# A change to a kernel

A Trainium2 kernel in raw Bass. Each change is traced through the code before it is run; then its result is given, and at the end why.

## The inputs

From the reference program:

~~~python
D_MODEL = 1024
BATCH = 1
SEQ = 256
DEPTH = 4
N_MIXERS = 3
N_A = (DEPTH + 2) // 3
N_B = (DEPTH + 1) // 3
N_C = DEPTH // 3
ATTN_GROUPS = ((128, 1), (512, 4), (2048, 16))
N_GROUPS = len(ATTN_GROUPS)
HEADS_PER_GROUP = 16
HEAD_DIM = 64
ROT_DIM = HEAD_DIM // 4
ROPE_THETA = 500000.0
QKV_WIDTH = 3 * N_GROUPS * HEADS_PER_GROUP * HEAD_DIM
ATTN_OUT_WIDTH = HEADS_PER_GROUP * HEAD_DIM
SC_WIDTH = 3
CONF_CONV_WIDTH = 31
FFN_DIM = 2816
FFN_CONV_WIDTH = 3
EPS_RMS = 1e-6
EPS_LN = 1e-5
NEG_INF = -1e30
DEPTH_2 = 1
N_META = 16
A_HEADS = 4
A_DK = 64
A_DV = 2 * A_DK
B_HEADS = 4
B_DQ = 128
B_DC = 256
B_DV = 128
IDX_HEADS = 8
IDX_DIM = 64
IDX_TOPK_MAX = 256
REL_BUCKETS = 32
REL_MAX_DIST = 128
N_BIAS_HEADS = A_HEADS + B_HEADS
D_FF = 2816
Q_BLOCK = 128
EPS = 1e-6
A_SCALE = A_DK ** -0.5
B_SCALE = B_DC ** -0.5
N_IN = sum(IN_SIZES)
IN_SPLITS = [int(v) for v in np.cumsum(IN_SIZES)[:-1]]
D_MIX = A_HEADS * A_DV + B_HEADS * B_DV
_drawn_inputs = setup_inputs
def setup_inputs(seed=0):
    out = dict(first_inputs(seed))
    for name, value in second_inputs(seed + 1).items():
        if name != "x":
            out[name + "_2"] = value
    return out
def setup_inputs(seed=0):
    import zlib
    import numpy as np
    out = dict(_drawn_inputs(seed))
    spreads = {}
    factors = {'cc_b_pw1': 7.819,
     'cc_b_dw': 3.794,
     'cc_ln_b': 7.971,
     'cc_b_pw2': 4.695,
     'rel_bias_2': 5.611,
     'ffn1_norm_2': 8.0,
     'mix_norm_2': 7.46,
     'a_q_norm_2': 8.0,
     'a_k_norm_2': 8.0,
     'a_lambda_q2_2': 26.448,
     'a_lambda_k2_2': 22.84,
     'a_subln_2': 200.0,
     'b_kv_norm_2': 8.0,
     'b_q_norm_2': 8.0,
     'ffn2_norm_2': 23.109,
     'a_lambda_q1_2': 8.0,
     'a_lambda_k1_2': 8.0}
    for name, (base, spread) in spreads.items():
        noise = np.random.default_rng([zlib.crc32(name.encode()), seed]).standard_normal(out[name].shape)
        drawn = base * np.exp(spread * noise) if base else spread * noise
        out[name] = __import__('jax').numpy.asarray(drawn.astype(out[name].dtype))
    for name, factor in factors.items():
        out[name] = (out[name] * factor).astype(out[name].dtype)
    return out
~~~

## The kernel

This version passes the check below. Parts that the changes do not touch are left out, as marked.

~~~python
import math
from contextlib import ExitStack
import numpy as np
import concourse.bass as bass
from concourse import mybir
F32 = mybir.dt.float32
F32R = mybir.dt.float32r
BF16 = mybir.dt.bfloat16
I32 = mybir.dt.int32
ALU = mybir.AluOpType
ACT = mybir.ActivationFunctionType
AX = mybir.AxisListType.X
# ... lines 13 to 15 left out
TW = SEQ + META
D = 1024
# ... lines 18 to 26 left out
SW = 256
# ... lines 28 to 31 left out
BUCKETS = 32
# ... lines 33 to 46 left out
def constants():
# ... lines 48 to 55 left out
    half = BUCKETS // 2
    for i in range(SKEW - 1):
# ... lines 58 to 60 left out
        elif n < half:
            b = n
        else:
            large = np.float32(np.log(np.float32(n) / np.float32(half))) / np.float32(math.log(128 / half))
            b = min(half + int(np.float32(large * np.float32(half))), BUCKETS - 1)
# ... lines 66 to 77 left out
TABLES = {"ffn_in": ACT.Silu, "swiglu": ACT.Silu, "cc_in": ACT.Sigmoid, "qk": ACT.Exp}
FIRST_BY_K = ("qk", "sc_ch", "cc_in", "ffn_in", "swiglu", "z")
class Phase:
    def __init__(self, kind, n, kts, src, c0=META, w=SEQ, gain=0, bias=None, scale=1.0, layer=0, no=0):
        self.kind, self.n, self.kts, self.src = kind, n, kts, src
# ... lines 83 to 85 left out
        self.s0, self.off, self.base, self.before, self.prev, self.nxt = 0, 0, {}, None, None, None
        self.ko = kind in FIRST_BY_K
    def slab(self, j):
        return self.s0 + j - self.off
    def slot(self, j):
        return self.slab(j) % 2
# ... lines 92 to 110 left out
def build(nc, A, out):
# ... lines 112 to 136 left out
    for l in range(DEPTH):
        kind = l % 3
        gain = dict(gain=A["mix_norm_post"][l:l + 1, :])
        phases.append(Phase("prenorm", 0, [], None, gain=col["mix_norm_pre"] + l * KD, c0=META, w=SEQ))
# ... lines 141 to 160 left out
        phases.append(Phase("prenorm", 0, [], None, gain=col["ffn_norm_pre"] + l * KD, c0=META, w=SEQ))
        phases.append(Phase("ffn_in", 11, K8, cols(A["ffn_w_in"][l], (0, FF), (SW, SW)), layer=l))
        phases.append(Phase("out", 1, O22, wide(A["ffn_w_out"][l], O22), gain=A["ffn_norm_post"][l:l + 1, :]))
        phases.append(Phase("postnorm", 0, [], None))
    def swiglu(tag, c0, w):
        phases.append(Phase("prenorm", 0, [], None, gain=col[tag + "_norm_2"], c0=c0, w=w))
        g, u = kmajor(A[tag + "_w_gate_2"][0]), kmajor(A[tag + "_w_up_2"][0])
        phases.append(Phase("swiglu", 11, K8, lambda i, j: (g, u)[j][:, :, bass.ds(i * SW, SW)], c0=c0, w=w))
        phases.append(Phase("add", 2, K22, ffn_out(A[tag + "_w_down_2"][0]), c0=c0, w=w, scale=0.5))
    swiglu("ffn1", 0, TW)
    phases.append(Phase("prenorm", 0, [], None, gain=col["mix_norm_2"], c0=0, w=TW))
# ... lines 172 to 178 left out
    swiglu("ffn2", META, SEQ)
    s = 0
    count = dict(t=0, da=2, db=2, mid=0, pre=0, post=0, tok=0, chn=0, hid=0, hh=0, fm=2, fs=2, tap=0, sc=0)
    previous = None
    streams = []
    for ph in phases:
        ph.s0 = s
        ph.off = int(ph.ko and previous is None and count["post"] > 0)
        ph.base = dict(count)
        ph.before = previous
        s += ph.n * ph.spb - ph.off
# ... lines 190 to 198 left out
        if ph.kind == "prenorm":
            count["pre"] += 1
            count["tok" if previous is None else "chn"] += 1
        if ph.kind == "postnorm":
            count["post"] += 1
        ph.follows = None
        if ph.kind in ("add", "postnorm"):
# ... lines 206 to 210 left out
        if ph.kind in ("ffn_in", "swiglu"):
            count["hid"] += KF
            count["hh"] += KF
        if ph.kind == "ffn_in":
# ... lines 215 to 217 left out
        if ph.kind in ("attention", "sc_b", "cc_mid"):
            count["hid"] += KD
        if ph.kind in ("sc_b", "cc_mid"):
            count["hh"] += KD
        if ph.kind in ("ffn_in", "cc_in", "swiglu", "sc_b"):
            count["sc"] += 4 * ph.n
    norm = None
    for ph, after in zip(phases, phases[1:]):
        ph.follows, after.prior, ph.next = after.kind, ph, after
    for ph in phases:
        norm = ph if ph.kind == "prenorm" else norm
        ph.norm = norm
        if ph.kind == "prenorm":
            ph.dense = ph.next
        if ph.kind == "postnorm":
            ph.dense = ph.next.next
    for prev, ph in zip(streams, streams[1:]):
        prev.nxt, ph.prev = ph, prev
    final = Phase("end", 0, [], None)
    final.base, final.before = count, previous
    n_par_loads = par_loads()
    with ExitStack() as ctx:
        def sb(name, shape, dt=F32):
            return ctx.enter_context(nc.sbuf_tensor(name, shape, dt))
        def sem(name):
            return ctx.enter_context(nc.semaphore(name))
        raw = [sb(f"raw{j}", [P, KD, SW]) for j in range(2)]
        w_hi = [sb(f"w_hi{j}", [P, KD, SW], F32R) for j in range(2)]
        w_lo = [sb(f"w_lo{j}", [P, KD, SW], F32R) for j in range(2)]
# ... lines 247 to 250 left out
        base = nc.sbuf_base
# ... lines 252 to 260 left out
        R_Q = region(48 * SEQ * 4)
# ... lines 262 to 267 left out
        w2_by = {kind: [put(f"w2_{part}_{kind}", [P, KD, SW], at + KD * SW * 4 * part, F32R) for part in range(2)]
                 for kind, at in (("ffn_in", R_M), ("sc_ch", R_M), ("cc_in", R_M), ("qk", R_Q + 8704), ("swiglu", R_Q + 8704))}
# ... lines 270 to 283 left out
        spread = put("spread", [P, 3, P], R_Q + 30 * D + D // 4)
# ... lines 285 to 313 left out
        ident = sb("ident", [P, P])
# ... lines 315 to 332 left out
        lexp = small[:, 18:20]
        sub08 = small[:, 20:21]
        rcol, rcol8 = small[:, 44:47], small[:, 48:51]
        gq8, eps_q = small[:, 52:53], small[:, 53:54]
        hstat = sb("hstat", [P, 30])
        hms = hstat[:, 28:30]
        osum, obias, ostd, orstd = cols1[:, 0:4], cols1[:, 4:6], cols1[:, 6:8], cols1[:, 8:10]
        hsum, hbias, hstd, rtok = cols1[:, 10:15], cols1[:, 15:17], cols1[:, 17:20], cols1[:, 20:23]
        relb = small[0:BUCKETS + 1, 32:40]
        iwq = sb("iwq", [P, 16])
        mark = sb("mark", [P, 27])
        warm = sb("warm", [P, 64])
        mstat = sb("mstat", [P, 56])
        top8 = sb("top8", [P, 16])
        ps = ctx.enter_context(nc.psum_tensor("ps", [P, 8, 512], F32))
# ... lines 348 to 354 stand in the diff
        par_landed, par_landed_pool = sem("par_landed"), sem("par_landed_pool")
        pos_landed, lam_landed, rel_landed = sem("pos_landed"), sem("lam_landed"), sem("rel_landed")
        consts_cast, par_turned, par_ready = sem("consts_cast"), sem("par_turned"), sem("par_ready")
        start_set, chain, lam_exp, cc_silu = sem("start_set"), sem("chain"), sem("lam_exp"), sem("cc_silu")
        relw_ready, rel_done, skew_ready, skew_stored, bias_landed = (
            sem("relw_ready"), sem("rel_done"), sem("skew_ready"), [sem(f"skew_stored{j}") for j in range(2)],
            sem("bias_landed"))
        trig_ready, lprod_ready, lam_done, lam_ready = (
            sem("trig_ready"), sem("lprod_ready"), sem("lam_done"), sem("lam_ready"))
        arg_ready = sem("arg_ready")
        sq_ready, sum_done, std_ready, rpre_ready, ahi_ready, a_ready = (
            sem("sq_ready"), sem("sum_done"), sem("std_ready"), sem("rpre_ready"), sem("ahi_ready"), sem("a_ready"))
        h_ready, osq_ready, obias_ready, hT_ready = sem("h_ready"), sem("osq_ready"), sem("obias_ready"), sem("hT_ready")
        scaled, rcol_done, rcol_ready, square_ready = (
            sem("scaled"), sem("rcol_done"), sem("rcol_ready"), sem("square_ready"))
        post_std, post_rstd, out_gained, turned = sem("post_std"), sem("post_rstd"), sem("out_gained"), sem("turned")
        hsq_ready, hst_ready, hag_ready, hms_ready, hstd_ready, rtok_ready = (
            sem("hsq_ready"), sem("hst_ready"), sem("hag_ready"), sem("hms_ready"), sem("hstd_ready"), sem("rtok_ready"))
        spread_ready, row_done, row_ready = sem("spread_ready"), sem("row_done"), sem("row_ready")
# ... lines 374 to 406 left out
        def bodies(eng, n, body, ko=False):
            lo = 1 if ko else 0
            if ko:
                body(0, False)
            if n > lo + 1:
                with eng.Fori(lo, n - 1) as i:
                    body(i, False)
            body(n - 1, True)
        def slot_free(eng, ph, i, j):
# ... lines 416 to 418 left out
            if ph.off and isinstance(i, int) and (i, j) in ((0, 1), (1, 0)):
# ... lines 420 to 438 left out
        def first_slab_from(ph):
            return {"attention": 1, "cc_mid": 1, "sc_b": 3, "ffn_in": 6}[ph.prior.kind]
# ... lines 441 to 458 left out
        def slab_view(t, ph, j, slot):
            if ph.kind in ("out", "v"):
                return wide_view(t[slot], ph.kts[j])
            if ph.kind == "ckv" and j == 1:
                return t[slot][:, :, 0:72]
            return t[slot][:, 0:ph.kts[j], :]
# ... lines 465 to 492 left out
        def gn_squares(act, n):
            for k, src in enumerate(norms[n][0]):
                slot = tiles_before[n] + k
                if slot >= KD:
                    owner = max(m for m in range(len(norms)) if tiles_before[m] <= slot - KD)
                    act.wait_ge(gn_sum, owner + 1)
                act.activation(work[:, slot % KD, 0:src.shape[-1]], src, ACT.Square).then_inc(gn_sq, 1)
# ... lines 500 to 548 left out
        def load_table(act, func):
            loaded[0] += 1
            act.activation(warm[:, loaded[0]:loaded[0] + 1], ident[:, 0:1], func)
# ... lines 552 to 615 left out
        def mix2_vector(dve, B, link):
# ... lines 617 to 646 left out
            def weigh(n):
# ... lines 648 to 650 left out
                if n < 8:
# ... lines 652 to 655 left out
                    dve.tensor_scalar(diag2[b][0], ident[:], s2_rinv[b][:, 0:1], None, ALU.mult)
                    dve.wait_ge(s2_part, n + 1)
                    dve.tensor_scalar(diag2[b][1], ident[:], s2_lam[b], -1.0, ALU.mult, ALU.mult).then_inc(s2_prob, 1)
# ... lines 659 to 667 left out
            def low_a(u):
# ... lines 669 to 671 left out
                dve.scalar_tensor_tensor(out=hid_lo[:, head, cols_q], in0=ps[:, 1 + 2 * (u % 2), 0:P], scalar=sub08,
                                         in1=hid_hi[:, head, cols_q].bitcast(F32), op0=ALU.mult, op1=ALU.subtract
                                         ).then_inc(oa_lo, 1)
            def low_b(n):
# ... lines 676 to 678 left out
                dve.tensor_tensor(hid_lo[:, 4 + head, cols_q], ps[:, 7, 0:P], hid_hi[:, 4 + head, cols_q].bitcast(F32),
                                  ALU.subtract).then_inc(ob_lo, 1)
# ... lines 681 to 730 left out
        def mix2_tensor(pe, B):
# ... lines 732 to 749 left out
            for k, (k0, kn) in enumerate(KT):
                for c in range(2):
                    mm = pe.transpose(ps[0:kn, (4, 5, 7)[k], c * P:(c + 1) * P], z[:, 16 + c, k0:k0 + kn], ident[:])
# ... lines 753 to 755 left out
            def scores(n):
# ... lines 757 to 760 left out
                if n < 8:
                    for m in range(2):
                        pe.matmul(ps[:, 2 * b + m, 0:w], ident[:], rel2[:, head, TW - w:TW], start=True, stop=False,
# ... lines 764 to 774 left out
            def turn(n):
# ... lines 776 to 778 left out
                for k, (k0, kn) in enumerate(KT[:2 + q]):
# ... lines 780 to 783 left out
                    else:
                        mm = pe.transpose(o, expd[b][0][:, k0:k0 + kn], ident[:])
# ... lines 786 to 814 left out
            def turn_a(u):
# ... lines 816 to 818 left out
                pe.transpose(ps[:, 1 + 2 * (u % 2), 0:P], o_tok[:, u, :], ident[:]).then_inc(oa_turned, 1)
# ... lines 820 to 835 left out
        def load_params(eng, share, landed):
            row, n = 0, 0
            for name, rows in param_rows():
                src = A[name]
                pieces = []
                if name in ("a_q_norm_2", "a_k_norm_2"):
                    for half in range(2):
                        pieces.append((p_stage[row % P:row % P + 1, row // P, half * HD:(half + 1) * HD], src))
# ... lines 844 to 859 left out
        def _(sp):
            xv = A["x"][0].rearrange("(t p) d -> p t d", p=P)
            sp.dma_start(ident[:], A["const"][:, C_IDENT:C_IDENT + P]).then_inc(ident_landed, 16)
            for t in range(2):
                sp.dma_start(h_tok[:, t, :], xv[:, t, :]).then_inc(x_landed, 16)
            cst = A["const"]
            sp.dma_start(blk64[:], cst[:, C_BLK:C_BLK + P]).then_inc(const_landed, 16)
            sp.dma_start(freq, cst[:, C_FREQ:C_FREQ + 2]).then_inc(const_landed, 16)
            sp.dma_start(mask_f[:], cst[:, C_MASK:C_MASK + 1024]).then_inc(const_landed, 16)
            sp.dma_start(pos_i[:], A["positions"].to_broadcast([P, SEQ])).then_inc(pos_landed, 16)
            for k, name in enumerate(("a_lambda_q1_2", "a_lambda_q2_2", "a_lambda_k1_2", "a_lambda_k2_2")):
                sp.dma_start(lvec[:, k:k + 1], A[name].rearrange("a d -> d a")).then_inc(lam_landed, 16)
            load_params(sp, 0, par_landed)
            sp.wait_ge(start_set, 1)
            sp.dma_start(relb[0:BUCKETS, :], A["rel_bias_2"]).then_inc(rel_landed, 16)
            for ph in phases:
                if not ph.n:
                    continue
                if ph.kind == "ckv":
                    sp.wait_ge(skew_stored[0], 16)
                    sp.wait_ge(skew_stored[1], 16)
                    sp.wait_ge(tile_done, ph.prior.base["t"])
                    skew = bass.AP(scratch.tensor, P - 1, [[N_BIAS * SKEW - 1, P], [SKEW, N_BIAS], [1, TW]])
                    sp.dma_start(rel2, skew).then_inc(bias_landed, 16)
                    sp.dma_start(tmp2[:, 0, :], A["const"][:, C_CAUSAL:C_CAUSAL + TW]).then_inc(bias_landed, 16)
                    sp.dma_start(uk[:], A["b_w_uk_2"][0].rearrange("h d c -> d h c")).then_inc(u_landed, 16)
                    sp.dma_start(uv[:], A["b_w_uv_2"][0].rearrange("h (c p) d -> p (h c) d", p=P)).then_inc(u_landed, 16)
                if ph.prev is rel_phase:
                    sp.wait_ge(hid_ready, rel_phase.base["hid"])
                    sp.dma_start(hot[:, 0:SKEW - 1], A["const"][0:BUCKETS + 1, C_HOT:C_HOT + SKEW - 1]
                                 ).then_inc(hot_landed, 16)
                def load(i, j, first=False):
                    src = ph.src(i, j)
                    if not first:
                        sp.wait_ge(lo_ready, i * ph.spb + (ph.slab(j) - 1))
                    sp.dma_start(slab_view(raw, ph, j, ph.slot(j)), src).then_inc(raw_landed[ph.slot(j)], 16)
# ... lines 896 to 901 stand in the diff
                if ph.kind == "out":
                    if ph.bias is not None:
                        sp.wait_ge(h_ready, 4 * ph.base["post"])
                        sp.dma_start(b_row[:], ph.bias.to_broadcast([P, D])).then_inc(bias_row_landed, 16)
                    for j in range(ph.spb):
                        load(0, j)
                        if j == first_slab_from(ph):
                            sp.wait_ge(tile_done, ph.base["t"])
                            sp.dma_start(raw2[:], ph.nxt.src(0, 0)).then_inc(raw2_landed, 16)
                    sp.wait_ge(hid_ready, ph.base["hid"])
                    if ph.base["post"]:
                        sp.wait_ge(h_ready, 4 * ph.base["post"])
                    sp.dma_start(g_row[:], ph.gain.to_broadcast([P, D])).then_inc(gain_landed, 16)
                    if ph.next.next.w == TW:
                        sp.dma_start(m_stage[:], A["meta_tokens_2"]).then_inc(meta_landed, 16)
                    continue
# ... lines 918 to 924 stand in the diff
                    lo = 1
                if ph.n > lo + 1:
                    with sp.Fori(lo, ph.n) as i:
                        for j in range(ph.spb):
                            load(i, j)
                elif ph.n > lo:
                    for j in range(ph.spb):
                        load(lo, j)
            sp.wait_ge(out_copied, 4)
            sp.dma_start(out[0].rearrange("(t p) d -> p t d", p=P), y_out[:]).then_inc(out_stored, 16)
            sp.wait_ge(out_stored, 16)
        @block.scalar
        def _(act):
            load_params(act, 1, par_landed)
            act.wait_ge(ident_landed, 16)
            act.wait_ge(const_landed, 48)
            act.copy(identb[:], ident[:]).then_inc(consts_cast, 1)
# ... lines 942 to 951 left out
            def split_hi(ph, i, j):
                act.wait_ge(raw_landed[ph.slot(j)], (i * (ph.spb // 2) + (ph.slab(j) // 2 + 1)) * 16)
                slot_free(act, ph, i, j)
                o, src = slab_view(w_hi, ph, j, ph.slot(j)), slab_view(raw, ph, j, ph.slot(j))
# ... lines 956 to 958 left out
                act.copy(o, src).then_inc(hi_ready, 1)
            def first_slab_hi(out):
                act.wait_ge(raw2_landed, 16 * (out.base["post"] + 1))
                act.wait_ge(hid_ready, out.base["hid"])
                act.copy(w2_by[out.nxt.kind][0][:], raw2[:]).then_inc(hi2_ready, 1)
            def split_ahead(ph, i, is_last):
                if not is_last:
                    split_hi(ph, i + 1, 0)
                elif ph.nxt is not None:
                    split_hi(ph.nxt, 0, ph.nxt.off)
# ... lines 969 to 977 left out
            for ph in phases:
                B = ph.base
                if ph.kind == "prenorm" and ph.before is None:
                    n, w = B["pre"], ph.w
                    if n:
                        rel_copies(act, ph.prior)
                    if n:
                        act.wait_ge(lo2_ready, B["post"])
                    for k in range(KD):
                        act.wait_ge(turned, KD * B["tok"] + k + 1)
# ... lines 988 to 994 left out
                    if ph.dense.off:
                        split_hi(ph.dense, 1, 0)
                    act.wait_ge(hms_ready, 2 * B["tok"] + 2)
# ... lines 998 to 1007 left out
                    if not ph.dense.off:
                        split_hi(ph.dense, 1, 0)
                    act.wait_ge(row_done, B["tok"] + 1)
                    act.copy(rpre[:, 0:w], ps[:, 7, 0:w]).then_inc(row_ready, 1)
                elif ph.kind == "prenorm":
                    n, c0, w = B["pre"], ph.c0, ph.w
# ... lines 1014 to 1018 left out
                    split_hi(ph.dense, 0, 1)
                    split_hi(ph.dense, 1, 0)
# ... lines 1021 to 1067 left out
                elif ph.kind == "out":
                    q0 = 4 * B["post"]
# ... lines 1070 to 1077 left out
                    def root(t, done):
                        act.wait_ge(osq_ready, q0 + done)
                        act.wait_ge(obias_ready, 2 * B["post"] + t + 1)
# ... lines 1081 to 1105 left out
                elif ph.kind == "ffn_in":
# ... lines 1107 to 1128 left out
                elif ph.kind in ("swiglu", "cc_in"):
                    w = ph.w
                    def body(i, is_last):
                        split_second(ph, i)
                        for j in range(2):
# ... lines 1134 to 1136 left out
                            if ph.kind == "swiglu":
# ... lines 1138 to 1237 left out
        def _(dve):
# ... lines 1239 to 1255 left out
            dve.tensor_copy(fold[0:HD], ident[0:HD, 0:HD])
            dve.tensor_copy(fold[HD:P], ident[HD:P, HD:P]).then_inc(fold_ready, 1)
# ... lines 1258 to 1262 left out
            link(dve.tensor_scalar(trig[0][:], trig[0][:], ROUND, None, ALU.subtract))
# ... lines 1264 to 1276 left out
            dve.tensor_scalar(trs[:, 0, :], trs[:, 1, :], 0.125, None, ALU.mult)
            dve.tensor_copy(halves(trc[:, 1, :]), by_parity(trig[5][:]))
            dve.tensor_scalar(halves(trc[:, 0, :]), by_parity(trig[5][:]), 0.125, None, ALU.mult).then_inc(tables_ready, 1)
            dve.wait_ge(par_ready, 2)
            dve.tensor_scalar(gq8, par[:, col["a_q_norm_2"]:col["a_q_norm_2"] + 1], 0.125, None, ALU.mult)
            dve.tensor_scalar(sub08, par[:, col["a_subln_2"]:col["a_subln_2"] + 1], (1.0 - LAM_INIT) * OA_SCALE, None, ALU.mult)
            dve.wait_ge(lam_exp, 1)
            dve.scalar_tensor_tensor(out=lam, in0=lexp[:, 0:1], scalar=LAM_INIT, in1=lexp[:, 1:2], op0=ALU.add,
                                     op1=ALU.subtract).then_inc(lam_ready, 1)
            dve.wait_ge(lam_ready, 1)
            def split_lo(ph, i, j):
                o, src, hi = (slab_view(t, ph, j, ph.slot(j)) for t in (w_lo, raw, w_hi))
                if ph.kind == "out" and j == 1:
                    dve.wait_ge(hi_half, ph.base["post"] + 1)
                    dve.tensor_tensor(o[:, 0:2, :], src[:, 0:2, :], hi[:, 0:2, :].bitcast(F32), ALU.subtract
                                      ).then_inc(lo_half, 1)
# ... lines 1293 to 1302 stand in the diff
                dve.tensor_tensor(lo[:], raw2[:], hi[:].bitcast(F32), ALU.subtract).then_inc(lo2_ready, 1)
            def split_ahead(ph, i, is_last):
# ... lines 1305 to 1311 stand in the diff
                if not ph.first_by_k(i):
                    split_lo(ph, i, 1)
            def ahead(ph, i, is_last):
                if not ph.first_by_k(i):
                    split_ahead(ph, i, is_last)
            def a_low(pre, k):
                dve.wait_ge(ahi_ready, KD * pre.base["pre"] + k + 1)
                if pre.before is None and pre.w == TW:
                    dve.wait_ge(hT_ready, k + 1)
                src = turned_h(k, pre.w) if pre.before is None else h[:, k, pre.c0:pre.c0 + pre.w]
                hi, lo = a_hi[:, k, 0:pre.w], a_lo[:, k, 0:pre.w]
                if pre.follows == "qk":
                    src, hi, lo = by_parity(src), halves(hi), halves(lo)
                dve.scalar_tensor_tensor(out=lo, in0=src, scalar=par[:, pre.gain + k:pre.gain + k + 1],
                                         in1=hi.bitcast(F32), op0=ALU.mult, op1=ALU.subtract).then_inc(a_ready, 1)
# ... lines 1327 to 1341 left out
            def gain(post, n):
                dve.wait_ge(osq_ready, 4 * post + n + 1)
                if n == 3:
                    dve.wait_ge(h_ready, 4 * post + 1)
                dve.tensor_tensor(gained[n % 3][:], out_chunk(n), g_row[:, (n // 2) * 512:(n // 2 + 1) * 512], ALU.mult
                                  ).then_inc(out_gained, 1)
            def residual(post, n):
                dve.wait_ge(out_gained, 4 * post + n + 1)
                dve.scalar_tensor_tensor(out=h_chunk(n), in0=gained[n % 3][:], scalar=orstd[:, n % 2:n % 2 + 1],
                                         in1=h_chunk(n), op0=ALU.mult, op1=ALU.add).then_inc(h_ready, 1)
            split_lo(streams[0], 0, 0)
            split_lo(streams[0], 0, 1)
            for ph in phases:
                B = ph.base
                if ph.kind == "prenorm":
                    n, w = B["pre"], ph.w
                    def moments(c):
                        at = 12 * (c % 2) + 6 * (c // 2)
                        dve.bn_stats(hstat[:, at:at + 6], h_chunk(c)).then_inc(hst_ready, 1)
                    def mean_square(t):
                        dve.wait_ge(hst_ready, 4 * B["tok"] + 4)
                        dve.bn_aggr(hstat[:, 24 + 2 * t:26 + 2 * t], hstat[:, 12 * t:12 * t + 12]).then_inc(hag_ready, 1)
                    def mean_square_end(t):
                        dve.wait_ge(hag_ready, 2 * B["tok"] + 2)
                        mean = hstat[:, 24 + 2 * t:25 + 2 * t]
                        dve.scalar_tensor_tensor(out=hms[:, t:t + 1], in0=mean, scalar=mean, in1=hstat[:, 25 + 2 * t:26 + 2 * t],
                                                 op0=ALU.mult, op1=ALU.add).then_inc(hms_ready, 1)
                    def mean_squares():
                        mean_square(0)
                        mean_square(1)
                        mean_square_end(0)
                        mean_square_end(1)
                    def factors():
# ... lines 1375 to 1380 stand in the diff
                            op.then_inc(spread_ready, 1)
                    if ph.before is not None:
                        for k in range(KD):
                            a_low(ph, k)
                    elif not n:
                        dve.wait_ge(x_landed, 32)
                        for k in range(KD):
                            a_low(ph, k)
                            if k < 4:
                                moments(k)
                        mean_squares()
                        factors()
                    else:
                        a_low(ph, 0)
                        a_low(ph, 1)
                        gain(B["post"] - 1, 3)
                        a_low(ph, 2)
                        residual(B["post"] - 1, 3)
                        for k in range(3, KD):
                            a_low(ph, k)
                            if k < KD - 1:
# ... lines 1402 to 1408 stand in the diff
                    if ph.before is None:
                        if w == TW:
                            dve.wait_ge(hstd_ready, B["tok"] + 2)
                            link(dve.reciprocal(rtok[0:META, 2:3], hstd[0:META, 2:3]))
                            op = dve.tensor_scalar(spread[0:META, 2, 0:META], ident[0:META, 0:META], rtok[0:META, 2:3], None,
                                                   ALU.mult).then_inc(spread_ready, 1)
                        split_lo(ph.dense, 1, 0)
                        dve.wait_ge(row_ready, B["tok"] + 1)
                    else:
                        split_lo(ph.dense, 1, 0)
                        dve.wait_ge(std_ready, B["chn"] + 1)
                        dve.reciprocal(rpre[:, 0:w], std[:, 0:w]).then_inc(rpre_ready, 1)
                        dve.wait_ge(rpre_ready, B["chn"] + 1)
                elif ph.kind == "postnorm":
                    def factor(t):
                        dve.wait_ge(post_std, 2 * B["post"] + t + 1)
                        dve.reciprocal(orstd[:, t:t + 1], ostd[:, t:t + 1]).then_inc(post_rstd, 1)
                        dve.wait_ge(post_rstd, 2 * B["post"] + t + 1)
                    gain(B["post"], 2)
                    factor(0)
                    residual(B["post"], 0)
                    factor(1)
                    residual(B["post"], 1)
                    residual(B["post"], 2)
# ... lines 1433 to 1488 left out
                elif ph.kind == "out":
# ... lines 1490 to 1500 left out
                    dve.wait_ge(gain_landed, 16 * (B["post"] + 1))
                    gain(B["post"], 0)
                    gain(B["post"], 1)
# ... lines 1504 to 1527 left out
                elif ph.kind == "attention":
# ... lines 1529 to 1540 left out
                    def low(k):
                        dve.wait_ge(o_hi, h0 + k + 1)
                        dve.tensor_tensor(by_parity(hid_lo[:, k, 0:SEQ]), halves(ps[:, 6 + k % 2, 0:SEQ]),
                                          by_parity(hid_hi[:, k, 0:SEQ]).bitcast(F32), ALU.subtract).then_inc(hid_ready, 1)
# ... lines 1545 to 1559 left out
                elif ph.kind == "ffn_in":
# ... lines 1561 to 1582 left out
                elif ph.kind in ("swiglu", "cc_in"):
# ... lines 1584 to 1589 left out
                    def body(i, is_last):
# ... lines 1591 to 1594 left out
                        for j in range(2):
                            dve.wait_ge(drained_a, i * 2 + (B["da"] + j + 1))
                            if ph.kind == "swiglu":
# ... lines 1598 to 1600 left out
                        for j in range(2):
                            dve.wait_ge(tile_done, i * 4 + (B["t"] + 3 + j))
                            dve.wait_ge(scaled, i * 4 + (B["sc"] + 3 + j))
                            if ph.kind == "swiglu":
# ... lines 1605 to 1655 left out
                elif ph.kind == "cc_mid":
# ... lines 1657 to 1671 left out
                    def moments(t, half):
                        at = 16 + 12 * t + 6 * half
                        return dve.bn_stats(cstat[:, at:at + 6], ps[:, 2 * t + half, :])
# ... lines 1675 to 1686 left out
                        dve.reciprocal(cstat[:, 12 + t:13 + t], cstat[:, 14 + t:15 + t]).then_inc(cc_rstd, 1)
                    for half in range(2):
                        for t in range(2):
                            dve.wait_ge(cc_rstd, t + 1)
                            dve.tensor_scalar(xn[:, t, half * 512:(half + 1) * 512], ps[:, 2 * t + half, :],
                                              cstat[:, 2 * t:2 * t + 1], cstat[:, 12 + t:13 + t], ALU.subtract, ALU.mult
                                              ).then_inc(cc_norm, 1)
                    for k in range(KD):
                        dve.wait_ge(hid_hi_ready, B["hh"] + k + 1)
                        dve.tensor_tensor(hid_lo[:, k, 0:SEQ], work[:, k, 0:SEQ], hid_hi[:, k, 0:SEQ].bitcast(F32),
                                          ALU.subtract).then_inc(hid_ready, 1)
                elif ph.kind == "mix2":
                    mix2_vector(dve, B, link)
        @block.gpsimd
        def _(pool):
# ... lines 1702 to 1708 stand in the diff
                            if ph.kind == "ffn_in":
                                pool.wait_ge(silu_ready, i * 2 + (B["fs"] + j + 1))
                                pool.wait_ge(drained_b, i * 2 + (B["db"] + j + 1))
                                pool.tensor_tensor(hs[:, j, 0:w], sg[:, j, 0:w], cv[:, 2 + j, :], ALU.mult
                                                   ).then_inc(hid_mul, 1)
                                pool.wait_ge(hid_mul, i * 2 + (B["fm"] + j + 1))
                            else:
                                pool.wait_ge(drained_b, i * 2 + (B["db"] + j + 1))
                            hi = hid_hi[:, bass.ds(i * 2 + j, 1), 0:w].rearrange("p a t -> p (a t)")
                            lo = hid_lo[:, bass.ds(i * 2 + j, 1), 0:w].rearrange("p a t -> p (a t)")
                            pool.tensor_copy(hi, hs[:, j, 0:w]).then_inc(hid_hi_ready, 1)
                            pool.wait_ge(hid_hi_ready, i * 2 + (B["hh"] + j + 1))
                            pool.tensor_tensor(lo, hs[:, j, 0:w], hi.bitcast(F32), ALU.subtract).then_inc(hid_ready, 1)
                    bodies(pool, ph.n, body)
                elif ph.kind == "cc_in":
# ... lines 1724 to 1727 left out
                    pool.wait_ge(row_ready, B["tok"])
# ... lines 1729 to 1736 left out
                elif ph.kind == "sc_b":
                    for k in range(KD):
                        pool.wait_ge(hid_hi_ready, B["hh"] + k + 1)
                        pool.tensor_tensor(hid_lo[:, k, 0:SEQ], work[:, k, 0:SEQ], hid_hi[:, k, 0:SEQ].bitcast(F32),
                                           ALU.subtract).then_inc(hid_ready, 1)
# ... lines 1742 to 1765 left out
        def _(pe):
# ... lines 1767 to 1769 left out
            for t in range(n_par_tiles):
                r = min(P, n_par - t * P)
                mm = pe.transpose(ps[:, 4 + t // 4, (t % 4) * P:(t % 4) * P + r], p_stage[0:r, t, :], ident[0:r, 0:r])
# ... lines 1773 to 1787 left out
            def slab_split(ph, i, j):
                pe.wait_ge(lo_ready, i * ph.spb + (ph.slab(j) + 1))
            for ph in phases:
# ... lines 1791 to 1793 left out
                elif ph.ko:
                    w = TW if ph.kind == "z" else ph.w
                    pre = ph.norm
                    n, tok = pre.base["pre"], pre.before is None
                    h0 = 4 * (pre.base["post"] - 1)
# ... lines 1799 to 1801 left out
                    def turn_tokens(k, t):
                        at = w - SEQ + t * P
                        return pe.transpose(ps[:, 4 + k % 4, at:at + P], h_tok[:, t, k * P:(k + 1) * P], ident[:])
                    def turn_meta(k):
                        if w == TW:
                            if k == 0:
                                pe.wait_ge(meta_landed, 16)
                            pe.transpose(ps[:, 4 + k % 4, 0:META], m_stage[:, k * P:(k + 1) * P], ident[0:META, 0:META])
# ... lines 1810 to 1815 left out
                    def keep_on(count):
                        if n and pre.prior not in gaps:
                            for _ in range(count):
                                pe.matmul(ps[:, 3, :], identb[:], maskb[:, 0:512], start=True, stop=True)
                    if tok:
                        if n:
# ... lines 1822 to 1824 left out
                            pe.wait_ge(h_ready, h0 + 1)
# ... lines 1826 to 1828 left out
                        if n:
                            keep_on(3)
                            pe.wait_ge(h_ready, h0 + 2)
# ... lines 1832 to 1837 left out
                        if n and pre.prior in gaps:
                            pe.wait_ge(skew_ready, rel_heads[gaps.index(pre.prior)][-1] + 1)
                    if ph.off:
                        wh, wl = w2_by[ph.kind]
                        pe.wait_ge(lo2_ready, pre.base["post"])
                    else:
                        wh, wl = w_hi[ph.slot(0)], w_lo[ph.slot(0)]
                        slab_split(ph, 0, 0)
                    bank_free(ph, 0, 0)
                    bank_free(ph, 0, 1)
                    for k in range(KD):
# ... lines 1849 to 1859 left out
                        if n and tok and k == 1:
                            pe.wait_ge(out_gained, h0 + 4)
                            turn_later(3)
                        if n and tok and k == 2:
                            pe.wait_ge(h_ready, h0 + 4)
                            turn_later(4)
                        if tok and (2 if n else 1) <= k < 5:
                            turn_later(k + 3)
                    def squares_sum():
                        for k in range(KD):
                            pe.wait_ge(sq_ready, KD * pre.base["chn"] + k + 1)
                            mm = pe.matmul(ps[:, 7, 0:w], ones[:], work[:, k, 0:w], start=(k == 0), stop=(k == KD - 1))
                        mm.then_inc(sum_done, 1)
                    def spread_row():
                        pe.wait_ge(spread_ready, pre.base["tok"] + 1)
                        if w == TW:
                            pe.wait_ge(hT_ready, KD)
                            pe.matmul(ps[:, 7, 0:META], ones[0:META, :], spread[0:META, 2, 0:META], start=True, stop=True)
                        for t in range(2):
                            at = w - SEQ + t * P
                            o, src = ps[:, 7, at:at + P], spread[:, t, :]
                            if ph.kind == "qk":
                                o, src = halves(ps[:, 7, 0:SEQ])[:, :, t * HD:(t + 1) * HD], by_parity(src)
                            mm = pe.matmul(o, ones[:], src, start=True, stop=True)
                        mm.then_inc(row_done, 1)
                    if not tok:
                        squares_sum()
                    def tile(i, j):
                        c, slot = slice((j % 2) * P, (j % 2 + 1) * P), ph.slot(j // 2)
# ... lines 1889 to 1902 stand in the diff
                    tile(None, 3)
                    with pe.Fori(1, ph.n) as i:
                        for j in range(4):
                            if j % 2 == 0:
                                slab_split(ph, i, j // 2)
                            tile(i, j)
                    if ph.kind == "qk":
                        pe.wait_ge(row_ready, pre.base["tok"] + 1)
                        for t in range(2):
                            mm = pe.transpose(ps[:, 6, 32 * t:32 * t + 32], rpre[0:32, t * P:(t + 1) * P], ident[0:32, 0:32])
                        mm.then_inc(rcol_done, 1)
                elif ph.kind == "v":
                    with pe.Fori(0, ph.n) as i:
                        for j in range(2):
                            slab_split(ph, i, j)
                            wh, wl = wide_view(w_hi[ph.slot(j)], 4), wide_view(w_lo[ph.slot(j)], 4)
# ... lines 1919 to 1929 left out
                elif ph.kind == "sc_b":
                    with pe.Fori(0, ph.n) as i:
                        for j in range(4):
                            if j % 2 == 0:
                                slab_split(ph, i, j // 2)
                            bank_free(ph, i, j)
                            c = slice((j % 2) * P, (j % 2 + 1) * P)
                            for k in range(KD):
                                mm = mm3(ps[:, j, 0:SEQ], w_hi[ph.slot(j // 2)][:, k, c], w_lo[ph.slot(j // 2)][:, k, c],
                                         a_hi[:, k, 0:SEQ], a_lo[:, k, 0:SEQ], k == 0, k == KD - 1)
                            mm.then_inc(tile_done, 1)
                elif ph.kind == "out":
                    kf = sum(ph.kts[0::2])
                    pe.wait_ge(row_ready, B["tok"])
                    for j in range(ph.spb):
                        if j == 1:
                            pe.wait_ge(lo_half, B["post"] + 1)
                        else:
                            slab_split(ph, 0, j)
                        k0 = sum(ph.kts[j % 2:j:2])
                        wh, wl = wide_view(w_hi[ph.slot(j)], ph.kts[j]), wide_view(w_lo[ph.slot(j)], ph.kts[j])
                        for t in range(2):
                            n, c = 2 * (j % 2) + t, slice(t * P, (t + 1) * P)
                            for k in range(ph.kts[j]):
                                if j == 1 and t == 0 and k == 2:
                                    slab_split(ph, 0, 1)
# ... lines 1956 to 1963 left out
                elif ph.kind == "add":
# ... lines 1965 to 1969 left out
                    with pe.Fori(0, ph.n) as i:
                        for pair in range(2):
                            k0 = 0
                            for part in range(ph.spb // 2):
                                s = ph.spb // 2 * pair + part
                                slab_split(ph, i, s)
                                for t in range(2):
# ... lines 1977 to 1980 left out
                                    for k in range(ph.kts[s]):
                                        if j == 0 and ph.spb == 6:
                                            pe.wait_ge(hid_ready, B["hid"] - kf + k0 + k + 1)
                                        mm = mm3(ps[:, 4 + j, 0:w], w_hi[ph.slot(s)][:, k, c], w_lo[ph.slot(s)][:, k, c],
# ... lines 1985 to 1991 left out
                elif ph.kind == "ckv":
                    pe.wait_ge(rpre_ready, ph.norm.base["chn"] + 1)
                    for t, (t0, tn) in enumerate(KT):
                        mm = pe.transpose(ps[0:tn, 6, 32 * t:32 * t + 32], rpre[0:32, t0:t0 + tn], ident[0:32, 0:32])
                    mm.then_inc(rcol_done, 1)
                    for j in range(3):
                        if j % 2 == 0:
                            slab_split(ph, 0, j // 2)
                        bank_free(ph, 0, j)
                        c = slice((j % 2) * P, (j % 2 + 1) * P)
                        for k in range(KD):
                            mm = mm3(ps[:, j, 0:TW], w_hi[ph.slot(j // 2)][:, k, c], w_lo[ph.slot(j // 2)][:, k, c],
# ... lines 2004 to 2007 left out
                    for q in range(2):
                        c = slice(META + q * P, META + (q + 1) * P)
                        for k in range(KD):
                            mm = mm3(ps[:, 3, 8 * q:8 * q + 8], a_hi[:, k, c], a_lo[:, k, c],
                                     w_hi[ph.slot(1)][:, k, HD:HD + 8], w_lo[ph.slot(1)][:, k, HD:HD + 8], k == 0, k == KD - 1)
                    mm.then_inc(tile_done, 1)
                    gn_sums(pe, 3)
                elif ph.kind == "va":
                    for j in range(4):
                        if j % 2 == 0:
                            slab_split(ph, 0, j // 2)
                        bank_free(ph, 0, j)
                        parts = [(META, 0)] if j % 2 == 0 else [(META + P, 0), (0, SW)]
                        for t0, c0 in parts:
                            c = slice(t0, t0 + P)
                            for k in range(KD):
                                mm = mm3(ps[:, j, c0:c0 + SW], a_hi[:, k, c], a_lo[:, k, c],
                                         w_hi[ph.slot(j // 2)][:, k, :], w_lo[ph.slot(j // 2)][:, k, :], k == 0, k == KD - 1)
# ... lines 2026 to 2035 left out
                elif ph.kind == "attention":
# ... lines 2037 to 2053 left out
                    def turn(n):
                        for x in range(2):
# ... lines 2056 to 2058 left out
                            for c in range(4):
                                mm = pe.transpose(ps[:, 4 + x, c * P:(c + 1) * P], prob[:, 2 * (n % 2) + x, c * P:(c + 1) * P],
                                                  ident[:])
# ... lines 2062 to 2087 left out
                elif ph.kind == "cc_mid":
# ... lines 2089 to 2100 left out
                    def turn(t, k):
                        return pe.transpose(ps[:, 2 * t + k // 4, (k % 4) * P:(k % 4 + 1) * P],
                                            cacc[:, k, t * P:(t + 1) * P], ident[:])
# ... lines 2104 to 2123 left out
                    for n in range(4):
                        pe.matmul(out_chunk(n), ident[:], b_row[:, (n // 2) * 512:(n // 2 + 1) * 512], start=True, stop=False)
                    for k in range(KD):
# ... lines 2127 to 2131 left out
                        for t in range(2):
                            mm = pe.transpose(ps[:, (0, 2, 1, 3)[k % 4], t * P:(t + 1) * P], xn[:, t, k * P:(k + 1) * P], ident[:])
# ... lines 2134 to 2136 left out
            for t in range(2):
                for k in range(KD):
                    h_wait(pe, final, k)
                    mm = pe.transpose(ps[:, 2 * t + k // 4, (k % 4) * P:(k % 4 + 1) * P],
                                      h[:, k, META + t * P:META + (t + 1) * P], ident[:])
# ... lines 2142 to 2164 left out
~~~

## The check

Each version is built for the chip and then run in the instruction-level simulator with its race detector on. The run must end, and the outputs must be finite and agree with the reference within bounds. A version can fail by a data race, a semaphore race, a deadlock, NaN or inf, wrong values, a read of memory that it has not written, or a refusal by the build. The simulator fills memory that was never written with NaN and refuses most reads of bytes that still belong to an earlier tile.

## Change 1, to the kernel above

~~~diff
--- before.py
+++ after.py
@@ -348,7 +348,7 @@
         raw_landed = [sem(f"raw_landed{j}") for j in range(2)]
         hi_ready, lo_ready, mid_used = sem("hi_ready"), sem("lo_ready"), sem("mid_used")
         hi_half, lo_half = sem("hi_half"), sem("lo_half")
-        raw2_landed, hi2_ready, lo2_ready, lo_first = sem("raw2_landed"), sem("hi2_ready"), sem("lo2_ready"), sem("lo_first")
+        raw2_landed, hi2_ready, lo2_ready, lo_second = sem("raw2_landed"), sem("hi2_ready"), sem("lo2_ready"), sem("lo_second")
         tile_done, drained_a, drained_b = sem("tile_done"), sem("drained_a"), sem("drained_b")
         x_landed, ident_landed, const_landed = sem("x_landed"), sem("ident_landed"), sem("const_landed")
         hot_landed = sem("hot_landed")
@@ -896,6 +896,8 @@
                 if ph.kind in ("z", "cc_in"):
                     for i in range(ph.n):
                         for j in range(ph.spb):
+                            if ph.off and i == 1 and j == 1:
+                                sp.wait_ge(lo_second, ph.norm.base["post"])
                             if i or j >= ph.off:
                                 load(i, j)
                     continue
@@ -918,7 +920,10 @@
                 lo = 0
                 if ph.off:
                     load(0, 1)
-                    lo = 1
+                    load(1, 0)
+                    sp.wait_ge(lo_second, ph.norm.base["post"])
+                    load(1, 1)
+                    lo = 2
                 if ph.s0 == 0:
                     for j in range(2):
                         load(0, j, first=True)
@@ -1293,10 +1298,10 @@
                     o, src, hi = o[:, 2:, :], src[:, 2:, :], hi[:, 2:, :]
                 dve.wait_ge(hi_ready, i * ph.spb + (ph.slab(j) + 1))
                 dve.tensor_tensor(o, src, hi.bitcast(F32), ALU.subtract).then_inc(lo_ready, 1)
-            def split_low_half(ph, half):
-                o, src, hi = (slab_view(t, ph, 1, ph.slot(1))[:, 4 * half:4 * half + 4, :] for t in (w_lo, raw, w_hi))
+            def split_low_half(ph):
+                o, src, hi = (slab_view(t, ph, 1, ph.slot(1))[:, 0:4, :] for t in (w_lo, raw, w_hi))
                 dve.wait_ge(hi_ready, ph.slab(1) + 1)
-                dve.tensor_tensor(o, src, hi.bitcast(F32), ALU.subtract).then_inc((lo_first, lo_ready)[half], 1)
+                dve.tensor_tensor(o, src, hi.bitcast(F32), ALU.subtract).then_inc(lo_ready, 1)
             def first_slab_lo(out):
                 dve.wait_ge(hi2_ready, out.base["post"] + 1)
                 hi, lo = w2_by[out.nxt.kind]
@@ -1305,7 +1310,7 @@
                 if not is_last:
                     split_lo(ph, i + 1, 0)
                 elif ph.nxt is not None and ph.nxt.off:
-                    split_low_half(ph.nxt, 0)
+                    split_low_half(ph.nxt)
                 elif ph.nxt is not None:
                     split_lo(ph.nxt, 0, 0)
             def split_second(ph, i):
@@ -1375,6 +1380,8 @@
                         dve.wait_ge(hstd_ready, B["tok"] + 1)
                         dve.reciprocal(rtok[:, 0:2], hstd[:, 0:2]).then_inc(rtok_ready, 1)
                         dve.wait_ge(rtok_ready, B["tok"] + 1)
+                        if n and w != TW:
+                            return
                         for t in range(2):
                             op = dve.tensor_scalar(spread[:, t, :], ident[:], rtok[:, t:t + 1], None, ALU.mult)
                         if w != TW:
@@ -1402,7 +1409,6 @@
                                 dve.wait_ge(h_ready, 4 * B["post"] - 3 + (k - 3))
                                 moments(k - 3)
                         mean_squares()
-                        split_low_half(ph.dense, 1)
                         factors()
                     if n and not ph.dense.off:
                         split_lo(ph.dense, 0, 1)
@@ -1702,7 +1708,17 @@
             load_params(pool, 2, par_landed_pool)
             for ph in phases:
                 B = ph.base
-                if ph.kind in ("ffn_in", "swiglu"):
+                if ph.kind == "prenorm" and ph.dense.off:
+                    o, src, hi = (slab_view(t, ph.dense, 1, ph.dense.slot(1))[:, 4:8, :] for t in (w_lo, raw, w_hi))
+                    pool.wait_ge(hi_ready, ph.dense.slab(1) + 1)
+                    pool.wait_ge(h_ready, 4 * B["post"])
+                    pool.tensor_tensor(o, src, hi.bitcast(F32), ALU.subtract).then_inc(lo_second, 1)
+                    if ph.w != TW:
+                        pool.wait_ge(rtok_ready, B["tok"] + 1)
+                        for t in range(2):
+                            op = pool.tensor_scalar(spread[:, t, :], ident[:], rtok[:, t:t + 1], None, ALU.mult)
+                        op.then_inc(spread_ready, 1)
+                elif ph.kind in ("ffn_in", "swiglu"):
                     w = ph.w
                     def body(i, is_last):
                         for j in range(2):
@@ -1889,14 +1905,11 @@
                         bank_free(ph, 0 if i is None else i, j)
                         for k in range(KD):
                             if ph.off and i is None and j == 2 and k == 4:
-                                slab_split(ph, 0, 1)
+                                pe.wait_ge(lo_second, pre.base["post"])
                             mm = mm3(ps[:, j, 0:w], w_hi[slot][:, k, c], w_lo[slot][:, k, c],
                                      a_hi[:, k, 0:w], a_lo[:, k, 0:w], k == 0, k == KD - 1)
                         mm.then_inc(tile_done, 1)
-                    if ph.off:
-                        pe.wait_ge(lo_first, pre.base["post"])
-                    else:
-                        slab_split(ph, 0, 1)
+                    slab_split(ph, 0, 1)
                     tile(None, 2)
                     if tok:
                         spread_row()
~~~

### Trace

1. Hunks in order.
   - The semaphore `lo_first` becomes `lo_second`.
   - SP, z/cc_in path: a wait on `lo_second` before load (1,1).
   - SP, general path: loads (0,1), (1,0), a wait, then (1,1), with `lo = 2`.
   - DVE `split_low_half`: only slices 0:4 of `w_lo`, incrementing `lo_ready`; its caller loses the second argument.
   - DVE `factors`: returns before the `spread` writes when `n and w != TW`.
   - DVE prenorm: the second half split is removed.
   - Pool: a new prenorm branch writes slices 4:8 of `w_lo`, increments `lo_second`, then writes `spread` and increments `spread_ready`.
   - PE: `slab_split(ph, 0, 1)` now comes before tile 2, and `lo_second` is waited at k == 4.

2. Values of `lo_second`. A phase has off = 1 when it is `ko`, `previous is None` and `post > 0`. Layer 0's first prenorm has post 0 and off 0. Layer 0's ffn_in has post 1, so Pool's first increment brings the count to 1, and `pre.base["post"]` is 1. Each further postnorm adds one, followed by one prenorm with an off phase. After four layers post is 8, and ffn1's prenorm gives increment 8. The channel prenorm before z or ffn2 has `previous` set, so off is 0 and there is no increment. Only Pool increments this semaphore, so waits of 1 to 8 agree with it.

3. Values of `lo_ready`. With off = 1, (0,1) is slab s0, (1,0) is s0+1 and (1,1) is s0+2. The increment for s0 now comes with the first half, once per phase as before, when the second half gave it. PE waits `ph.slab(1)+1` = s0+1, so slices 0:4 are ready at tile 2. DVE's exact place in the `out` phase is among the lines left out; the call stands in `split_ahead` under `is_last`.

4. Does an earlier `lo_ready` let SP overwrite `raw` while Pool still reads it? Load (1,0) waits for s0 and goes to the other slot, (s0+1)%2. Load (1,1) goes to the slot of s0, and its `lo_ready` value s0+1 would now be met before Pool's half. `sp.wait_ge(lo_second, ph.norm.base["post"])` stands before it on both paths, which covers that slot. Load (2,0) is s0+3, in the other slot; (2,1) waits for `lo_ready` s0+3, long after.

5. SP loop shape. For ffn_in, n = 11: static (0,1), (1,0), (1,1), then `Fori(2, 11)`. That is the old sequence with one trip peeled. With n = 3, the `elif` loads i = 2. The `ph.s0 == 0` branch cannot apply to a phase with off = 1. Phases with n = 2 would load nothing more, which is also complete.

6. Can `w_hi` or `w_lo` of that slot be overwritten under Pool? The hi split of (1,1) waits for `raw_landed` of that slot, and the load behind it waits for `lo_second`. So Pool's read of `w_hi` is finished. DVE's lo split of (1,1) waits for that hi. Towards the past, Pool waits for `hi_ready, ph.dense.slab(1) + 1`, the same value as DVE in `split_low_half`, so the ACT write is complete. The slot release by PE lies behind `slot_free`, partly left out, before that hi split and as valid for Pool as for DVE. The halves 0:4 and 4:8 are disjoint.

7. PE reads. Tile 2 with i None runs k = 0..3 on DVE's half, then `pe.wait_ge(lo_second, pre.base["post"])` precedes k = 4. Tile 3 follows on the same queue. Tiles 0 and 1 use `w2_by`, not this slot. For a phase without off, `slab_split(ph, 0, 1)` is the former else branch.

8. Who writes `spread` now? n = 0: DVE. n > 0 and w == TW: DVE, with the meta part and the increment later in the prenorm. n > 0, w = SEQ: the early return, and Pool's `if ph.w != TW` takes over. Each token prenorm has just one increment. The other callers with `ph.before` set do not call `factors`.

9. Ordering of `spread`. Pool waits for `rtok_ready, B["tok"] + 1`, incremented by the reciprocal, so `rtok` is written. DVE reached that after the previous prenorm's `row_ready` wait, which follows `row_done`, hence PE's earlier reads of `spread` are finished. PE waits for `spread_ready` tok+1. Could DVE's and Pool's increments swap? The next prenorm's increment needs DVE past `row_ready`, which needs PE past the former `spread_ready`. The values are chained, and no other increment can meet the wait.

10. Aliasing. `spread` starts at R_Q + 30*1024 + 256 = 30976 and takes 1536 bytes, to 32512. `w2_by` for qk is at 8704 to 25088, disjoint. Other tenants of R_Q are partly left out. Pool writes after `h_ready` 4*post and after `rtok_ready`, so after the same DVE point at which DVE used to write. Afterwards DVE still waits for `row_ready` before draining the new phase, and that lies behind PE's read of Pool's data. `rtok` is rewritten only a prenorm later, behind the same chain.

11. `ident` on Pool: it is loaded by DMA. DVE copied from it into `fold` at the start, and `rtok_ready` comes later from DVE; PE's transposes stand before it as well. So Pool's read follows the landing by way of that chain.

12. Deadlock? Pool needs hi of s0, which needs load (0,1), issued before SP's new wait. Pool needs `h_ready` 4*post, whose last increment is DVE's `residual(..., 3)` in the prenorm; that and the `a_low` calls before it depend on ACT and PE transposes that precede tile 2. ACT's `split_hi(ph.dense, 1, 0)` needs load (1,0), which SP issues before waiting. `rtok_ready` needs ACT's roots and `hms_ready`, not PE's tile 2. PE at k == 4 waits only for Pool's first instruction, before Pool's `rtok_ready` wait. No cycle closes. DVE lost a `hi_ready` wait, but its next split has its own.

13. Legality. Pool's operands are all SBUF; the Trainium skill's PSUM page bars Pool only from PSUM. A subtract into an fp32r tile is the form Pool already runs into `hid_lo`. `tensor_scalar` with a [P,1] fp32 scalar on Pool is new in the printed lines, and the Trainium skill does not say that it is refused. Pool's inputs stay on their own partitions and come from other engines behind waits, so the cores' independence does not bite.

14. Pool's branch chain. The new `if` comes first and catches only prenorm phases with off; the printed branches name other kinds. The left-out ones cannot be checked.

15. Weighing: no fault was found. The riskiest new access is Pool's late read of `raw` and `w_hi` slices 4:8 while `lo_ready` already counts the slab; SP's `sp.wait_ge(lo_second, ph.norm.base["post"])` before load (1,1) closes it. The remaining doubt rests on left-out lines of the `out` phase, on R_Q's other tenants and on the Pool `tensor_scalar`. The forecast is a pass.

Verdict before the run: it passes the check (chance of passing: 83 in 100).

### Result

The version passed the check. It also gave the right result on a Trainium2 chip.

## Why change 1 passed

A near version failed with a data race:

~~~text
RaceCondition: Single-core race (core 0)
READ(raw0) without proper synchronization with prior op WRITE(raw0) that updates raw_landed0 to 352, but this READ only waited on raw_landed0 >= 336. The prior op is SDMA packets on HWDGE queue of SP (qSPDynamicHW) engines 0,1,2,3,4,5,6,7,8,9,10,11,12,13,14,15 (#66 on engine 0).
[cut]
~~~

From that version to this one:

~~~diff
--- before.py
+++ after.py
@@ -897,4 +897,6 @@
                     for i in range(ph.n):
                         for j in range(ph.spb):
+                            if ph.off and i == 1 and j == 1:
+                                sp.wait_ge(lo_second, ph.norm.base["post"])
                             if i or j >= ph.off:
                                 load(i, j)
@@ -919,5 +921,8 @@
                 if ph.off:
                     load(0, 1)
-                    lo = 1
+                    load(1, 0)
+                    sp.wait_ge(lo_second, ph.norm.base["post"])
+                    load(1, 1)
+                    lo = 2
                 if ph.s0 == 0:
                     for j in range(2):
~~~

The weak place is `raw`. DVE's `split_low_half` now does only slices `0:4` yet increments `lo_ready` for the whole slab (0,1), while Pool reads slices `4:8` later, after `h_ready`.

Load (1,1) goes to that slot, and its own wait, `lo_ready >= i * ph.spb + (ph.slab(j) - 1)`, equals s0+1, which DVE's half already meets. `sp.wait_ge(lo_second, ph.norm.base["post"])` before load (1,1) holds SP until Pool's subtract has completed. That stands on the general path and on the z/cc_in path.

The near version lacks both waits. Its message fits: the reader was covered only to `raw_landed0 >= 336`, and the load reaching 352 is one load (16) later in the same slot. The pair is Pool's `tensor_tensor` and load (1,1): the lines that differ only hold that load behind Pool's `lo_second`, and ACT's and DVE's reads of the slab already come before the `lo_ready` value that the load waits on. The phase is likely layer 0's ffn_in: QKV_WIDTH 9216 gives 36 slabs, and a 1024-by-1024 output matrix likely four, so s0 is 40 and its slab is the 21st load into `raw0`, 21*16 = 336.

The rule comes from the code and the message: a load may reuse a slot that other engines' instructions read, as ACT, DVE and Pool read `raw` here, only after waits that cover every one of those readers.

The trace in hindsight. The forecast was right. Step 4 decided it: load (1,1) shares the slot, its `lo_ready` value s0+1 is met before Pool's half, and `lo_second` closes it; the near version's run confirms that hazard. Step 3 left DVE's place in the `out` phase open, step 6 leaned on the partly omitted `slot_free`, step 10 on unseen tenants of R_Q, step 14 on omitted Pool branches; step 13 took the type of `hid_lo` from lines not printed. The result settles these for this run, including that Pool's `tensor_scalar` with a [P,1] scalar builds and gives right values.

To carry over. When half of a buffer's consumer work moves to another engine, check whether the counter that the next load into that slot waits on still covers both readers; if it counts only one half, look for a separate wait on the other before the load.
